# A change to a kernel

A Trainium2 kernel in Tile. Each change is traced through the code before it is run; then its result is given, and at the end why.

## The inputs

From the reference program:

~~~python
D_MODEL = 2048
BATCH = 1
SEQ = 256
DEPTH = 1
DEC_BATCH = 8
DEC_SEQ = 8
PAST_LEN = 2048
PAGE_SIZE = 128
D_MIX = D_MODEL
D_A = D_MIX // 2
A_HEADS = 8
A_EXPAND = 128
A_VDIM = D_A // A_HEADS
FORGET_DIM = A_HEADS * A_EXPAND
C_CONV = D_MIX - D_A
CONV_W = 31
CHUNK = 64
D_FF = 5632
MEM_LEN = 256
XA_HEADS = 4
XA_HDIM = 128
XA_DIM = XA_HEADS * XA_HDIM
D_IN = 2 * FORGET_DIM + 2 * D_A + 2 * C_CONV
EPS = 1e-6
FFN_RES = 0.5
kernel_name = 'hymba_hgrn2_conformer_macaron_step'
_drawn_inputs = setup_inputs
def setup_inputs(seed: int = 0) -> dict:
    key = jax.random.key(seed)
    ks = iter(jax.random.split(key, 48))
    def nrm(shape, scale):
        return scale * jax.random.normal(next(ks), shape, jnp.float32)
    def gain(shape):
        return 1.0 + nrm(shape, 0.05)
    return {
        'x_prompt': nrm((BATCH, SEQ, D_MODEL), 1.0),
        'x_sample': nrm((DEC_BATCH, DEC_SEQ, D_MODEL), 1.0),
        'mem_prompt': nrm((BATCH, MEM_LEN, D_MODEL), 1.0),
        'state_hgrn': nrm((DEPTH, DEC_BATCH, A_HEADS, A_EXPAND, A_VDIM), 0.1),
        'state_conv': nrm((DEPTH, DEC_BATCH, CONV_W - 1, C_CONV), 0.5),
        'cache_mem_k': nrm((DEPTH, DEC_BATCH, MEM_LEN, XA_HEADS, XA_HDIM), 1.0),
        'cache_mem_v': nrm((DEPTH, DEC_BATCH, MEM_LEN, XA_HEADS, XA_HDIM), 1.0),
        'norm_ffn1': gain((DEPTH, D_MODEL)),
        'ffn1_w_gate': nrm((DEPTH, D_MODEL, D_FF), D_MODEL ** -0.5),
        'ffn1_w_up': nrm((DEPTH, D_MODEL, D_FF), D_MODEL ** -0.5),
        'ffn1_w_down': nrm((DEPTH, D_FF, D_MODEL), D_FF ** -0.5),
        'norm_mix': gain((DEPTH, D_MODEL)),
        'w_in': nrm((DEPTH, D_MODEL, D_IN), D_MODEL ** -0.5),
        'hgrn_lb': nrm((DEPTH + 1, FORGET_DIM), 0.5),
        'hgrn_gnorm': gain((DEPTH, A_VDIM)),
        'conv_w': nrm((DEPTH, CONV_W, C_CONV), CONV_W ** -0.5),
        'conv_b': nrm((DEPTH, C_CONV), 0.02),
        'conv_ln_g': gain((DEPTH, C_CONV)),
        'conv_ln_b': nrm((DEPTH, C_CONV), 0.02),
        'w_out': nrm((DEPTH, D_MIX, D_MODEL), D_MIX ** -0.5),
        'norm_xattn': gain((DEPTH, D_MODEL)),
        'norm_mem': gain((DEPTH, D_MODEL)),
        'xattn_wq': nrm((DEPTH, D_MODEL, XA_DIM), D_MODEL ** -0.5),
        'xattn_wk': nrm((DEPTH, D_MODEL, XA_DIM), D_MODEL ** -0.5),
        'xattn_wv': nrm((DEPTH, D_MODEL, XA_DIM), D_MODEL ** -0.5),
        'xattn_wo': nrm((DEPTH, XA_DIM, D_MODEL), XA_DIM ** -0.5),
        'norm_ffn2': gain((DEPTH, D_MODEL)),
        'ffn2_w_gate': nrm((DEPTH, D_MODEL, D_FF), D_MODEL ** -0.5),
        'ffn2_w_up': nrm((DEPTH, D_MODEL, D_FF), D_MODEL ** -0.5),
        'ffn2_w_down': nrm((DEPTH, D_FF, D_MODEL), D_FF ** -0.5),
        'norm_final': gain((D_MODEL,)),
    }
def setup_inputs(seed=0):
    import zlib
    import numpy as np
    out = dict(_drawn_inputs(seed))
    spreads = {}
    factors = {'hgrn_gnorm': 3.158,
     'conv_b': 3.677,
     'conv_ln_b': 7.799,
     'norm_xattn': 8.0,
     'norm_ffn2': 3.359}
    for name, (base, spread) in spreads.items():
        noise = np.random.default_rng([zlib.crc32(name.encode()), seed]).standard_normal(out[name].shape)
        drawn = base * np.exp(spread * noise) if base else spread * noise
        out[name] = __import__('jax').numpy.asarray(drawn.astype(out[name].dtype))
    for name, factor in factors.items():
        out[name] = (out[name] * factor).astype(out[name].dtype)
    return out
~~~

## The kernel

This version passes the check below. Parts that the changes do not touch are left out, as marked.

~~~python
import contextlib
import dataclasses
import numpy as np
import concourse.bacc as bacc
import concourse.bass as bass
import concourse.tile as tile
from concourse import bass_utils, mybir
F32 = mybir.dt.float32
F32R = mybir.dt.float32r
U8 = mybir.dt.uint8
AF = mybir.ActivationFunctionType
ALU = mybir.AluOpType
AX = mybir.AxisListType
P = 128
DM = 2048
KT = DM // P
FF = 5632
FT = FF // P
NP = 256
NS = 64
T = NP + NS
NSEQ = 8
TS = 8
NH = 8
NC = 8
TAPS = 31
PAD = TAPS - 1
USEQ = PAD + TS
UW = PAD + NP + NSEQ * USEQ
XH = 4
MEM = 256
XCUTS = ((0, 1), (1, 2), (2, 4), (4, 6), (6, 8), (8, 12), (12, 16))
HEAD = 5
EPS = 1e-6
PARTS = [8, 8, 8, 8, 8, 4]
LEVELS = [(0, T), (1, T), (2, T), (4, T), (8, NP), (16, NP), (32, NP), (64, NP)]
V_NORM = {"ffn1": 0, "mix": 16, "xattn": 32, "mem": 48, "ffn2": 64, "final": 80}
V_LB = 96
V_GN = 112
V_CB = 113
V_LG = 121
V_LBIAS = 129
V_CW = 137
V_TOT = V_CW + TAPS * NC
G_TOT = 2 * 3 * FT + 8 + 48 + 16 + 4 + 4
CRATE = 1.5
HRATE = 1.2
OUTPARTS = [list(range(7)), list(range(8, 16)) + [7]]
def out_order():
    for part, tiles in enumerate(OUTPARTS):
        behind = 0 if part else 4
        order = [(n, kt) for n in range(behind) for kt in tiles[:-1]] + [(n, tiles[-1]) for n in range(behind)]
        order += [(n, kt) for n in range(behind, KT) for kt in tiles]
        for n, kt in order:
            yield n, kt, kt == tiles[0], kt == tiles[-1], part
def mixer_order():
    convs = [("c", i) for i in range(NC)]
    heads = [("h", i) for i in range(NH)]
    return convs[:1] + [p for pair in zip(convs[1:], heads) for p in pair] + heads[-1:]
def restride(ap, offset, dims):
    base = ap.ap
    return dataclasses.replace(ap, offset=ap.offset + offset, ap=[list(base[0])] + [list(d) for d in dims])
def hymba(tc, A, O):
    nc = tc.nc
    count = [0]
    def tl(pool, shape, dt, tag, bufs):
        count[0] += 1
        return pool.tile(shape, dt, tag=tag, name=f"{tag}_{count[0]}", bufs=bufs)
    def after(ins, first):
        tc.add_manual_dep(
            ins.ins,
            first.ins.name,
            mybir.DependencyInfo(mybir.DependencyClass.NoSync, mybir.DependencyReason.DATA),
            reason="accumulation",
        )
    with (
        tc.tile_pool(name="const", bufs=1) as cp,
        tc.tile_pool(name="main", bufs=1) as mp,
        tc.tile_pool(name="psum", bufs=1, space=bass.MemoryType.PSUM) as pp,
    ):
        def phase(name):
            return tc.tile_pool(name=name, bufs=1, reuse_waits="tile")
        def acc():
            return tl(pp, [P, 512], F32, "acc", 4)
        def sm():
            return tl(pp, [P, 512], F32, "sm", 4)
        vec = cp.tile([P, V_TOT], F32, name="vec")
        x0 = cp.tile([P, KT + T], F32, name="x0")
        xparts = [x0[:, KT:].unsqueeze(1)]
        for k0, k1 in XCUTS[1:]:
            xparts.append(cp.tile([P, k1 - k0, T], F32, name=f"x{k0}"))
        xs = [xp[:, k - k0, :] for (k0, k1), xp in zip(XCUTS, xparts) for k in range(k0, k1)]
        ones = cp.tile([P, P], F32, name="ones")
        ident = cp.tile([P, P], F32, name="ident")
        eps = cp.tile([P, 1], F32, name="eps")
        msk = cp.tile([P, len(LEVELS), T], U8, name="msk")
        vmask = cp.tile([P, 2], F32, name="vmask")
        sel = cp.tile([P, NS], F32, name="sel")
        at = [cp.tile([P, T], F32, name=f"at{i}") for i in range(2)]
        lb = cp.tile([P, NH], F32, name="lb")
        oml = cp.tile([P, NH], F32, name="oml")
        noml = cp.tile([P, NH], F32, name="noml")
        kT = cp.tile([P, XH, MEM], F32, name="kT")
        vM = cp.tile([P, 2, 512], F32, name="vM")
        rmem = []
        def norm(name, k):
            c = V_NORM[name] + k
            return vec[:, c : c + 1]
        def split(hi, lo, src):
            nc.scalar.copy(hi, src)
            nc.vector.tensor_tensor(lo, src, hi.bitcast(F32), ALU.subtract)
        def pair(tag, w=T):
            return (tl(mp, [P, w], F32R, tag + "h", 16), tl(mp, [P, w], F32R, tag + "l", 17 if tag == "h" else 16))
        fetched = [0]
        units = []
        upos = [0]
        ahead = [4]
        def load(cuts=(0, 1024), queue=nc.sync):
            raw = tl(mp, [P, 1024], F32, "raw", 3)
            g, u = divmod(fetched[0], 2)
            for a, b in zip(cuts, cuts[1:]):
                (nc.sync if a else queue).dma_start(raw[:, a:b], A["w"][g, :, u * 1024 + a : u * 1024 + b])
            fetched[0] += 1
            return raw
        def halves():
            units.append((tl(mp, [P, 1024], F32R, "whi", 4), tl(mp, [P, 1024], F32R, "wlo", 4)))
            return units[-1]
        early = []
        def fetch():
            with tc.high_priority():
                raw = early.pop(0) if early else load()
                split(*halves(), raw)
        def unit():
            while len(units) < 2 * G_TOT and len(units) < upos[0] + ahead[0]:
                fetch()
            u = units[upos[0]]
            units[upos[0]] = None
            upos[0] += 1
            return u
        queues = []
        def pump():
            for q in queues:
                q["due"] = q.get("due", 0) + q["rate"]
                while q["due"] >= 1:
                    q["due"] -= 1
                    while q["jobs"]:
                        try:
                            with tc.high_priority() if q.get("first") else contextlib.nullcontext():
                                next(q["jobs"][0])
                            break
                        except StopIteration:
                            q["jobs"].pop(0)
        def drain():
            while any(q["jobs"] for q in queues):
                pump()
            queues.clear()
        mms = [0]
        pace = [4]
        def tick(n):
            mms[0] += n
            if mms[0] >= pace[0]:
                mms[0] -= pace[0]
                pump()
        def mm3(out, w, kk, xh, xl, first, last):
            hi = w[0][:, kk * P : (kk + 1) * P]
            lo = w[1][:, kk * P : (kk + 1) * P]
            nc.tensor.matmul(out, hi, xh, start=first, stop=False)
            nc.tensor.matmul(out, hi, xl, start=False, stop=False)
            nc.tensor.matmul(out, lo, xh, start=False, stop=last)
            tick(1)
        def strip(xg, ps, between=None):
            for half in range(2):
                if half and between is not None:
                    between()
                w = unit()
                for kk in range(8):
                    k = half * 8 + kk
                    mm3(ps, w, kk, *xg[k], k == 0, k == KT - 1)
        def root(r, ps, n):
            v = tl(mp, [P, r.shape[-1]], F32, "sq", 2)
            a = sm()[:, : r.shape[-1]]
            nc.scalar.activation(r, ps, AF.Sqrt, bias=eps, scale=1.0 / n)
            nc.scalar.activation(v, ps, AF.Identity, bias=eps, scale=1.0 / n)
            nc.vector.reciprocal(r, r)
            nc.scalar.activation(a, r, AF.Square)
            nc.vector.scalar_tensor_tensor(a, v, -0.5, a, ALU.mult, ALU.mult)
            nc.vector.scalar_tensor_tensor(r, a, 1.5, r, ALU.add, ALU.mult)
        class Stat:
            def __init__(self, tail=False):
                self.n = 0
                self.tail = tail
            def add(self, x):
                if self.n == 0:
                    self.total = tl(mp, [P, T], F32, "ssq", 1)
                    nc.scalar.activation(self.total, x, AF.Square)
                else:
                    s = tl(mp, [P, T], F32, "sq", 2)
                    nc.scalar.activation(s, x, AF.Square)
                    if self.n < KT - 1 or not self.tail:
                        nc.vector.tensor_tensor(self.total, self.total, s, ALU.add)
                    else:
                        self.last = s
                self.n += 1
            def rstd(self):
                ps = sm()
                nc.tensor.matmul(ps[:, :T], ones, self.total, start=True, stop=not self.tail)
                if self.tail:
                    nc.tensor.matmul(ps[:, :T], ones, self.last, start=False, stop=True)
                r = tl(mp, [P, T], F32, "r", 1)
                root(r, ps[:, :T], DM)
                return r
        def scaled_split(k, name, gain=None):
            h, l = pair("xg")
            gain = norm(name, k) if gain is None else gain
            nc.scalar.activation(h, xs[k], AF.Copy, scale=gain)
            nc.vector.scalar_tensor_tensor(l, xs[k], gain, h.bitcast(F32), ALU.mult, ALU.subtract)
            return h, l
        def ffn(pool, xg, done, head, setup=None, close=None):
            def gate(pg, r):
                t = tl(pool, [P, T], F32, "fa", 2)
                nc.vector.tensor_tensor(t, pg[:, :T], r, ALU.mult)
                nc.scalar.activation(t, t, AF.Silu)
                nc.vector.tensor_tensor(t, t, r, ALU.mult)
                return t
            def up(pu, t):
                hp = pair("h")
                h = tl(pool, [P, T], F32, "fb", 2)
                nc.vector.tensor_tensor(h, pu[:, :T], t, ALU.mult)
                split(*hp, h)
                return hp
            for pi, np_ in enumerate(PARTS):
# ... lines 232 to 254 left out
                for n in range(KT):
# ... lines 256 to 258 left out
                    if last_part and n < 2:
# ... lines 260 to 264 left out
                        for m, ps in enumerate(late):
                            mm3(ps[:, :T], w, m * np_ + np_ - 1, *hs[np_ - 1], False, True)
                            nc.vector.scalar_tensor_tensor(xs[m], ps[:, :T], 0.5, xs[m], ALU.mult, ALU.add)
                            done(m)
# ... lines 269 to 276 left out
        def first_strips(xg):
            with tc.manual_schedule():
                nc.gpsimd.memset(ones, 1.0)
                nc.gpsimd.memset(eps, EPS)
                warm = sm()
                for _ in range(7):
                    nc.tensor.matmul(warm[:, :P], ones, ones, start=True, stop=True)
                table = cp.tile([P, 1], F32, name="table")
                nc.scalar.copy(table, eps)
                nc.sync.dma_start(x0, A["x"][:, : KT + T])
                def load_x(i, queue):
                    k0, k1 = XCUTS[i]
                    queue.dma_start(xparts[i].rearrange("p a b -> p (a b)"), A["x"][:, KT + k0 * T : KT + k1 * T])
# ... lines 290 to 297 left out
                def x_tile(k):
                    if k:
                        xg.append(scaled_split(k, "ffn1", x0[:, k : k + 1]))
                    else:
                        h, l = pair("xg")
                        gain = x0[:, :1]
                        nc.vector.tensor_scalar(h, xs[0], gain, None, ALU.mult)
                        nc.vector.scalar_tensor_tensor(l, xs[0], gain, h.bitcast(F32), ALU.mult, ALU.subtract)
                        xg.append((h, l))
                def square(k):
                    if k == 0:
                        sq.append(tl(mp, [P, T], F32, "ssq", 1))
                        nc.scalar.activation(sq[0], xs[0], AF.Square)
                    else:
                        q = tl(mp, [P, T], F32, "sq", 2)
                        nc.scalar.activation(q, xs[k], AF.Square)
                        nc.vector.tensor_tensor(sq[0], sq[0], q, ALU.add)
                def cast(u, a, b):
                    if a == 0:
                        halves()
                    hi, lo = units[u]
                    split(hi[:, a:b], lo[:, a:b], raws[u][:, a:b])
                    if b == 1024:
                        if fetched[0] < nblocks // 8 + 4:
                            raws.append(load())
                        if parts:
                            load_x(parts.pop(0), nc.sync)
                        if len(raws) == 8:
                            nc.sync.dma_start(vec, A["vec"])
# ... lines 327 to 332 left out
                for u in range(nblocks // 8 + 2):
                    step = 256 if u == 0 else 512 if u == 1 else 1024
                    for a in range(0, 1024, step):
                        work.append((u * 8 + a // P, 1, cast, (u, a, a + step)))
                work.sort(key=lambda z: z[:2])
                ps = [sm() for _ in range(2)] + [acc() for _ in range(HEAD - 2)]
                for i in range(nblocks):
                    while work and work[0][0] <= i + 8:
# ... lines 341 to 351 left out
                early.extend(raws[len(units) :])
                tot = sm()
                nc.tensor.matmul(tot[:, :T], ones, sq[0], start=True, stop=True)
                r = tl(mp, [P, T], F32, "r", 1)
                root(r, tot[:, :T], DM)
# ... lines 357 to 360 left out
        def setup(fp):
            nc.sync.dma_start(ident, A["ident"])
            nc.sync.dma_start(vmask, A["vmask"])
            nc.sync.dma_start(sel, A["sel"])
            for i0 in range(0, len(LEVELS), 3):
                i1 = min(i0 + 3, len(LEVELS))
                t = tl(fp, [P, 3, T], F32, "t4k", 2)
                nc.sync.dma_start(t[:, : i1 - i0], A["msk"][:, i0:i1, :])
                nc.vector.tensor_copy(msk[:, i0:i1, :], t[:, : i1 - i0])
            nc.gpsimd.memset(at[0], 0.0)
            nc.gpsimd.memset(at[1], 0.0)
            l0 = vec[:, V_LB : V_LB + NH]
            l1 = vec[:, V_LB + NH : V_LB + 2 * NH]
            lmax = cp.tile([P, NH], F32, name="lmax")
            le0 = cp.tile([P, NH], F32, name="le0")
            le1 = cp.tile([P, NH], F32, name="le1")
            nc.vector.tensor_tensor(lmax, l0, l1, ALU.max)
            nc.vector.tensor_tensor(le0, l0, lmax, ALU.subtract)
            nc.vector.tensor_tensor(le1, l1, lmax, ALU.subtract)
            nc.scalar.activation(le0, le0, AF.Exp)
            nc.scalar.activation(le1, le1, AF.Exp)
            nc.vector.tensor_tensor(le1, le0, le1, ALU.add)
            nc.vector.reciprocal(le1, le1)
            nc.vector.tensor_tensor(lb, le0, le1, ALU.mult)
            nc.vector.tensor_scalar(oml, lb, -1.0, 1.0, ALU.mult, ALU.add)
            nc.vector.tensor_scalar(noml, lb, 1.0, None, ALU.subtract)
            mtot = tl(fp, [P, 1024], F32, "mtot", 1)
            for g in range(4):
                m = fp.tile([P, 4, MEM], F32, name=f"mem{g}")
                mems.append(m)
                flat = m.rearrange("p a b -> p (a b)")
                nc.sync.dma_start(flat, A["mem"][:, g, :])
                if g == 0:
                    nc.scalar.activation(mtot, flat, AF.Square)
                else:
                    s = tl(fp, [P, 1024], F32, "t4k", 2)
                    nc.scalar.activation(s, flat, AF.Square)
                    nc.vector.tensor_tensor(mtot, mtot, s, ALU.add)
            nc.vector.tensor_tensor(mtot[:, :512], mtot[:, :512], mtot[:, 512:], ALU.add)
            nc.vector.tensor_tensor(mtot[:, :MEM], mtot[:, :MEM], mtot[:, MEM:512], ALU.add)
            ps = sm()
            nc.tensor.matmul(ps[:, :MEM], ones, mtot[:, :MEM], start=True, stop=True)
            rmem.append(fp.tile([P, MEM], F32, name="rmem"))
            root(rmem[0], ps[:, :MEM], DM)
        with phase("ffn1") as fp:
            stat1 = Stat(True)
            mpairs = []
            def mem_tiles(n):
                for k in range(len(mpairs), n):
                    mx = mems[k // 4][:, k % 4, :]
                    nc.vector.scalar_tensor_tensor(mx, mx, norm("mem", k), rmem[0], ALU.mult, ALU.mult)
                    mpairs.append(pair("h", MEM))
                    split(*mpairs[k], mx)
            order = contextlib.ExitStack()
            def close(n):
                if n == PARTS[-1]:
                    order.enter_context(tc.manual_schedule(engines={mybir.EngineType.PE}))
                else:
                    mem_tiles(3 * n)
            ffn(fp, [], lambda n: stat1.add(xs[n]), first_strips, setup, close)
            mem_tiles(KT)
            pv = [acc() for _ in range(4)]
            xg = []
            for k in range(KT):
                mh, ml = mpairs[k]
                w = unit()
                for mt in range(2):
                    a = slice(mt * P, (mt + 1) * P)
                    for i in range(2):
                        b = slice(i * 512, i * 512 + 512)
                        ps = pv[2 * i + mt]
                        nc.tensor.matmul(ps, mh[:, a], w[0][:, b], start=k == 0, stop=False)
                        nc.tensor.matmul(ps, mh[:, a], w[1][:, b], start=False, stop=False)
                        nc.tensor.matmul(ps, ml[:, a], w[0][:, b], start=False, stop=k == KT - 1)
                if k == 2:
                    r = stat1.rstd()
                    for n in range(KT):
                        t = tl(fp, [P, T], F32, "gt", 2)
                        nc.vector.scalar_tensor_tensor(t, xs[n], norm("mix", n), r, ALU.mult, ALU.mult)
                        hp = pair("xg")
                        split(*hp, t)
                        xg.append(hp)
            for mt in range(2):
                nc.scalar.copy(vM[:, mt, :], pv[mt])
            nc.sync.dma_start(O["mv"], vM)
            kM = tl(fp, [P, 2, 512], F32, "t4k", 2)
            for mt in range(2):
                nc.scalar.copy(kM[:, mt, :], pv[2 + mt])
            nc.sync.dma_start(O["mk"], kM)
            order.close()
        with phase("mixer") as wk:
            def tmp(tag, bufs=2, w=T):
                return tl(wk, [P, w], F32, tag, bufs)
            ones_r = wk.tile([P, P], F32R, name="ones_r")
            nc.scalar.copy(ones_r, ones)
            qpad = wk.tile([P, NSEQ, 32], F32, name="qpad")
            nc.gpsimd.memset(qpad, 0.0)
            qks = wk.tile([P, 2, P], F32, name="qks")
            nc.gpsimd.memset(qks, 0.0)
            kpad = qks[:, 1, :]
            vpad = wk.tile([P, P], F32, name="vpad")
            nc.gpsimd.memset(vpad, 0.0)
            dws = [None] * NC
            csum = []
            oc = [None] * KT
            def keys():
                for h in range(XH):
                    ps = sm()
                    for mt in range(2):
                        s = slice(mt * P, (mt + 1) * P)
                        nc.tensor.transpose(ps[:, s], kM[:, mt, h * P : (h + 1) * P], ident)
                    nc.scalar.copy(kT[:, h, :], ps[:, :MEM])
            def conv_in(c):
                u = tl(wk, [P, UW], F32, "u", 3)
                nc.gpsimd.memset(u[:, :PAD], 0.0)
                nc.sync.dma_start(u[:, PAD + NP :], A["conv"][c])
                pa, pb = acc(), acc()
                strip(xg, pa[:, :T])
                if c == 0:
                    keys()
                strip(xg, pb[:, :T])
                us = u[:, PAD + NP :].rearrange("p (s j) -> p s j", j=USEQ)
                sg = tmp("sg", 1)
                nc.scalar.activation(sg, pb[:, :T], AF.Sigmoid)
                nc.vector.tensor_tensor(u[:, PAD : PAD + NP], pa[:, :NP], sg[:, :NP], ALU.mult)
                nc.vector.tensor_tensor(
                    us[:, :, PAD:],
                    pa[:, NP:T].rearrange("p (s j) -> p s j", j=TS),
                    sg[:, NP:].rearrange("p (s j) -> p s j", j=TS),
                    ALU.mult,
                )
                nc.sync.dma_start(O["conv"][c], u[:, NP:])
                return u, us
            def conv_taps(c, u, us):
                dw = tl(mp, [P, T], F32, "hl", 17)
                ds = dw[:, NP:].rearrange("p (s j) -> p s j", j=TS)
                cb = vec[:, V_CB + c : V_CB + c + 1]
                c0 = V_CW + c * TAPS
                wide = restride(vec[:, c0 : c0 + TAPS], 0, [[0, 2], [0, TS], [1, TAPS]])
                for j in range(TAPS):
                    cw = vec[:, c0 + j : c0 + j + 1]
                    if j == 0:
                        nc.vector.tensor_scalar(dw[:, :NP], u[:, :NP], cw, cb, ALU.mult, ALU.add)
                    else:
                        nc.vector.scalar_tensor_tensor(dw[:, :NP], u[:, j : j + NP], cw, dw[:, :NP], ALU.mult, ALU.add)
                    if j % 8 == 7 or j == TAPS - 1:
                        g = j // 8
                        pr = tl(wk, [P, 2, TS, TAPS], F32, "taps", 1)
                        win = restride(us[:, 2 * g : 2 * g + 2, :], 0, [[USEQ, 2], [1, TS], [1, TAPS]])
                        nc.vector.tensor_tensor(pr, win, wide, ALU.mult)
                        yield
                        nc.vector.tensor_reduce(ds[:, 2 * g : 2 * g + 2, :], pr, AX.X, ALU.add)
                    yield
                nc.scalar.activation(dw[:, NP:], dw[:, NP:], AF.Identity, bias=cb)
                dws[c] = dw
                if c == 0:
                    csum.append(tmp("csum", 1))
                    nc.scalar.copy(csum[0], dw)
                else:
                    nc.vector.tensor_tensor(csum[0], csum[0], dw, ALU.add)
            def conv_norm():
                ps = sm()
                nc.tensor.matmul(ps[:, :T], ones, csum[0], start=True, stop=True)
                mu = tmp("mu", 1)
                nc.scalar.mul(mu, ps[:, :T], 1.0 / (NC * P))
                vs = tmp("csum", 1)
                yield
                for c in range(NC):
                    nc.vector.tensor_tensor(dws[c], dws[c], mu, ALU.subtract)
                    if c == 0:
                        nc.scalar.activation(vs, dws[c], AF.Square)
                    else:
                        s = tl(mp, [P, T], F32, "sq", 2)
                        nc.scalar.activation(s, dws[c], AF.Square)
                        nc.vector.tensor_tensor(vs, vs, s, ALU.add)
                    yield
                for _ in range(7):
                    yield
                ps = sm()
                nc.tensor.matmul(ps[:, :T], ones, vs, start=True, stop=True)
                rs = tmp("mu", 1)
                root(rs, ps[:, :T], NC * P)
                yield
                for c in range(NC):
                    nc.vector.tensor_tensor(dws[c], dws[c], rs, ALU.mult)
                    nc.scalar.activation(
                        dws[c],
                        dws[c],
                        AF.Silu,
                        bias=vec[:, V_LBIAS + c : V_LBIAS + c + 1],
                        scale=vec[:, V_LG + c : V_LG + c + 1],
                    )
                    oc[NH + c] = pair("h")
                    split(*oc[NH + c], dws[c])
                    yield
            def head_in(h):
                s0 = tl(wk, [P, NSEQ, P], F32, "t4", 3)
                nc.sync.dma_start(s0, A["s0"][h])
                pf = acc()
                strip(xg, pf[:, :T])
                f = tmp("f")
                nc.scalar.activation(f, pf[:, :T], AF.Sigmoid)
                qk = tl(wk, [P, 2 * T], F32, "qk", 2)
                q, k = qk[:, :T], qk[:, T:]
                nc.scalar.activation(k, f, AF.Identity, bias=oml[:, h : h + 1], scale=noml[:, h : h + 1])
                nc.scalar.activation(f, f, AF.Identity, bias=lb[:, h : h + 1], scale=oml[:, h : h + 1])
                pq = acc()
                strip(xg, pq[:, :T])
                nc.scalar.activation(q, pq[:, :T], AF.Silu)
                late = {}
                hq["jobs"].append(head(h, s0, f, qk, late))
                pi = acc()
                strip(xg, pi[:, :T])
                vT = tmp("vT")
                nc.scalar.copy(vT[:, :P], pi[:, :P])
                nc.scalar.copy(vT[:, P:NP], restride(pi, NP - 1, [[-1, P]]))
                nc.scalar.copy(vT[:, NP:], pi[:, NP:T])
                late["v"] = vT
                pg = acc()
                strip(xg, pg[:, :T])
                gt = tmp("gt")
                nc.scalar.activation(gt, pg[:, :T], AF.Silu)
                late["g"] = gt
            def spread(dst, src):
                nc.scalar.copy(restride(dst, 0, [[16, NSEQ], [1, TS]]), restride(src, 0, [[TS, NSEQ], [1, TS]]))
            def level_of(H):
                if H == 2:
                    return 8, [[16, NSEQ], [2, 2], [1, 2]], [[TS, NSEQ], [4, 2], [1, 2]]
                return (0 if H == 4 else 12), [[16, NSEQ], [1, 4]], [[TS, NSEQ], [1 if H == 4 else 2, 4]]
            def backwards(src, tag):
                out = tl(wk, [P, P], F32, tag, 1)
                nc.scalar.copy(out, restride(src, NP - 1, [[-1, P]]))
                return out
            def to_tokens(srcs, tag, bufs):
                ps = sm()
                n = len(srcs)
                for b, src in enumerate(srcs):
                    nc.tensor.transpose(ps[:, b * P : (b + 1) * P], src, ident)
                out = tl(wk, [P, n, P], F32, tag, bufs)
                nc.scalar.copy(out.rearrange("p a b -> p (a b)"), ps[:, : n * P])
                return out
            def head(h, s0, f, qk, late):
                q, k = qk[:, :T], qk[:, T:]
                a = at[h % 2]
                fall = tmp("fall", 2)
                fp = f
                foff = 0
                yield
                dh, dl = tl(wk, [P, T], F32R, "oh", 1), tl(wk, [P, T], F32R, "ol", 1)
                nc.vector.tensor_tensor(fall, q, k, ALU.mult)
                split(dh, dl, fall)
                yield
                for i, (H, w) in enumerate(LEVELS):
                    g = sm()
                    if H == 0:
                        nc.tensor.matmul(g[:, :T], ones_r, dh, start=True, stop=False)
                        nc.tensor.matmul(g[:, :T], ones_r, dl, start=False, stop=True)
                    else:
                        kc = tl(wk, [P, P], F32, "kc", 2)
                        for off, src in ((0, restride(k, 0, [[2 * H, P // 2 // H], [1, H]])),
                                         (H, restride(k, NP - 1 - H, [[-2 * H, P // 2 // H], [-1, H]]))):
                            nc.scalar.copy(restride(kc, off, [[2 * H, P // 2 // H], [1, H]]), src)
                        nc.tensor.matmul(
                            g[:, :P], kc, restride(q, H, [[2 * H, P // H], [1, H]]), start=True, stop=True
                        )
                        if w == T:
                            to, cols, toks = level_of(H)
                            nc.scalar.copy(restride(qks[:, 0, :], to, cols), restride(q, NP + H, toks))
                            nc.scalar.copy(restride(kpad, to, cols), restride(k, NP, toks))
                        if H == 8:
                            nc.tensor.matmul(g[:, P:NP], kpad, qks[:, 0, :], start=True, stop=True)
                    if H == 0:
                        nc.vector.tensor_tensor(q, q, f, ALU.mult)
                    else:
                        nb = w // (2 * H)
                        dst = restride(qk, H, [[T - H, 2], [2 * H, nb], [1, H]])
                        mul = restride(fp, 0, [[1, 2], [2, nb], [0, H]])
                        nc.vector.tensor_tensor(dst, dst, mul, ALU.mult)
                        nf = fall[:, foff : foff + nb]
                        nc.vector.tensor_tensor(nf, restride(fp, 0, [[2, nb]]), restride(fp, 1, [[2, nb]]), ALU.mult)
                        if H == 4:
                            f8 = foff + NP // 8
                        fp = nf
                        foff += nb
                    if H == 0:
                        nc.vector.copy_predicated(a, msk[:, i, :], g[:, :T])
                    else:
                        nc.vector.copy_predicated(
                            *(restride(z, H, [[2 * H, P // H], [1, H]]) for z in (a, msk[:, i, :])),
                            g[:, :P].rearrange("p (a b) -> p a b", b=H),
                        )
                    if H == 8:
                        for j in (1, 2, 3):
                            to, cols, toks = level_of(LEVELS[j][0])
                            nc.vector.copy_predicated(
                                *(restride(z, NP + LEVELS[j][0], toks) for z in (a, msk[:, j, :])), restride(g, P + to, cols)
                            )
                    yield
                    yield
                f128 = foff - NP // P
                nc.scalar.copy(
                    restride(qpad.rearrange("p a b -> p (a b)"), 0, [[64, 4], [40, 2], [1, TS]]),
                    restride(q, NP, [[2 * TS, 4], [TS, 2], [1, TS]]),
                )
                spread(kpad, k[:, NP:])
                ket = to_tokens((k[:, :P], backwards(k, "kb"), kpad), "ket", 1)
                yield
                v = late["v"]
                spread(vpad, v[:, NP:])
                for H in (1, 2):
                    to, cols, toks = level_of(H)
                    nc.scalar.copy(restride(vpad, to, cols), restride(v, NP, toks))
                vt = to_tokens((v[:, :P], v[:, P:NP], vpad), "vt", 2)
                vm = tl(wk, [P, 2, P], F32, "vm", 1)
                def masked():
                    for i in range(2):
                        nc.scalar.activation(vm[:, i, :], vt[:, 2, :], AF.Copy, scale=vmask[:, i : i + 1])
                def scaled():
                    for i in range(NSEQ):
                        nc.scalar.activation(s0[:, i, :], s0[:, i, :], AF.Copy, scale=fall[:, f8 + i : f8 + i + 1])
                if h < NH - 1:
                    masked()
                yield
                px = sm()
                for i2 in range(2):
                    for c in range(4):
                        i = 2 * c + i2
                        rows = slice(32 * c, 32 * c + 32)
                        nc.tensor.matmul(
                            px[rows, :P],
                            qpad[:, i, :],
                            s0[:, i, :],
                            start=i2 == 0,
                            stop=i2 == 1,
                            tile_position=(0, 32 * c),
                        )
                xi = tl(wk, [P, P], F32, "xi", 1)
                nc.scalar.copy(xi, px[:, :P])
                yield
                if h == NH - 1:
                    yield
                po = sm()
                first = nc.tensor.matmul(po[:, :P], vt[:, 0, :], a[:, :P], start=True, stop=False, skip_group_check=True)
                def more(*args):
                    after(nc.tensor.matmul(*args, start=False, stop=True, skip_group_check=True), first)
                more(po[:, P:NP], vt[:, 1, :], a[:, P:NP])
                more(po[:, NP:T], vt[:, 2, :], a[:, NP:])
                more(po[:, NP:T], xi, sel)
                yield
                if h < NH - 1:
                    scaled()
                pu = sm()
                st = tl(wk, [P, 2, P], F32, "st", 1)
                for b in range(2):
                    nc.tensor.matmul(pu[:, b * P : (b + 1) * P], ket[:, b, :], vt[:, b, :], start=True, stop=True)
                yield
                nc.vector.tensor_copy(st[:, 0, :], pu[:, :P])
                nc.vector.scalar_tensor_tensor(
                    st[:, 1, :], st[:, 0, :], fall[:, f128 + 1 : f128 + 2], pu[:, P:NP], ALU.mult, ALU.add
                )
                nc.sync.dma_start(O["sp"][h], st[:, 1, :])
                if h == NH - 1:
                    masked()
                    scaled()
                yield
                more(po[:, P:NP], st[:, 0, :], q[:, P:NP])
                yield
                o2 = tmp("vT")
                nc.scalar.activation(o2, po[:, :T], AF.Square)
                pn = [sm()[:, : 2 * P], sm()[:, : 2 * P], sm()[:, : 2 * P], acc()[:, : 2 * P]]
                for c in range(4):
                    rows = slice(32 * c, 32 * c + 32)
                    nc.tensor.matmul(
                        pn[c],
                        ket[rows, 2, :],
                        vm[rows].rearrange("p a b -> p (a b)"),
                        start=True,
                        stop=True,
                        tile_position=(32 * c, 0),
                    )
                for c in range(4):
# ... lines 742 to 747 left out
                yield
                ps = sm()
                nc.tensor.matmul(ps[:, :T], ones_r, oh, start=True, stop=False)
                nc.tensor.matmul(ps[:, :T], ones_r, ol, start=False, stop=True)
                root(o2, ps[:, :T], P)
                yield
# ... lines 754 to 760 left out
            for kind, i in mixer_order():
                if kind == "c":
                    cq["jobs"].append(conv_taps(i, *conv_in(i)))
                    if i == NC - 1:
                        cq["jobs"].append(conv_norm())
                else:
                    head_in(i)
            while len(hq["jobs"]) > 1:
                pump()
            order = contextlib.ExitStack()
            order.enter_context(tc.manual_schedule(engines={mybir.EngineType.PE}))
            hq["first"] = True
            stat = Stat(True)
            xg = []
            open_ = {}
# ... lines 776 to 789 left out
        with phase("xattn") as ap:
# ... lines 791 to 795 left out
            pm = ap.tile([P, 1024], F32, name="pm")
            nc.gpsimd.memset(pm, 0.0)
            for h in range(XH):
                qm = ap.tile([P, NSEQ, 32], F32, name=f"qm{h}")
# ... lines 800 to 802 left out
            def load_kv(name, j):
                for g in range(4):
                    t = tl(ap, [P, 1024], F32, "kv", 8)
                    nc.sync.dma_start(t, A[name][j, g])
                    kv[name, j, g] = t
            def exps(ps, out, n, sums):
                mx = tl(ap, [P, n], F32, f"mx{n}", 2)
                nc.vector.tensor_reduce(mx, ps, AX.X, ALU.max)
                nc.vector.tensor_scalar(mx, mx, -scale, None, ALU.mult)
                for j in range(n):
                    nc.scalar.activation(
                        out[:, j, :], ps[:, j, :], AF.Exp, bias=mx[:, j : j + 1], scale=scale, accum_out=sums[:, j : j + 1]
                    )
                nc.vector.reciprocal(sums, sums)
            def qstrip(h):
                ps = acc()
                strip(xg, ps[:, :T], (lambda: roots.append(stat.rstd())) if h == 0 else None)
                q = tl(ap, [P, T], F32, "q", XH)
                nc.vector.tensor_tensor(q, ps[:, :T], roots[0], ALU.mult)
                nc.gpsimd.tensor_copy(
                    restride(qms[h].rearrange("p a b -> p (a b)"), 0, [[128, 2], [40, 4], [1, TS]]),
                    restride(q, NP, [[32, 2], [TS, 4], [1, TS]]),
                )
                qs.append(q)
                os_.append(pair("h"))
            def attend(h):
                for _ in range(5 if h == 0 else 2):
                    yield
                ps = sm()
                for j in range(2):
                    nc.tensor.matmul(
                        ps[:, j * 256 : (j + 1) * 256], qs[h][:, j * P : (j + 1) * P], kT[:, h, :], start=True, stop=True
                    )
                pr = tl(ap, [P, 2, MEM], F32, "pr", 2)
# ... lines 837 to 841 left out
                yield
                pt = sm()
                for mc in range(2):
                    for j in range(2):
# ... lines 846 to 850 left out
                yield
                po = sm()
                for mc in range(2):
                    nc.tensor.matmul(
# ... lines 855 to 857 left out
            def attend_sample(j):
                yield
                yield
                ps = sm()
                for i4 in range(4):
                    for c in range(4):
                        h, i = 2 * j + c // 2, (c % 2) * 4 + i4
                        nc.tensor.matmul(
# ... lines 866 to 869 left out
                            stop=i4 == 3,
                            tile_position=(0, c * 32),
                        )
                pr = tl(ap, [P, 1, MEM], F32, "prs", 2)
# ... lines 874 to 876 left out
                yield
                pt = sm()
                for mc in range(2):
                    nc.tensor.transpose(pt[:, mc * P : (mc + 1) * P], pr[:, 0, mc * P : (mc + 1) * P], ident)
                nc.vector.tensor_copy(
                    restride(pm, 0, [[P, 8], [40, 4], [1, TS]]), pt[:, :256].rearrange("p (a b c) -> p a b c", a=8, b=4)
                )
                yield
                po = sm()
                for mc in range(2):
                    for i4 in range(4):
                        for c in range(4):
# ... lines 889 to 891 left out
                            nc.tensor.matmul(
# ... lines 893 to 896 left out
                                stop=mc == 1 and i4 == 3,
                                tile_position=(0, c * 32),
                            )
                on = tl(ap, [P, P], F32, "on", 1)
                nc.vector.tensor_scalar(on, po[:, :P], sums, None, ALU.mult)
                yield
                pt = sm()
                nc.tensor.transpose(pt[:, :P], on, ident)
                for c in range(2):
# ... lines 906 to 930 left out
        with phase("ffn2") as fp:
            stat, stat1 = Stat(), Stat(True)
            def head(xg):
                pg, pu = acc(), acc()
                strip(xg, pg[:, :T])
                for k in range(KT):
                    stat.add(xs[k])
                strip(xg, pu[:, :T])
                return stat.rstd(), [(pg, pu)]
            def last(n):
                stat1.add(xs[n])
                if n < KT - 1:
                    nc.scalar.activation(xs[n], xs[n], AF.Copy, scale=norm("final", n))
                if n == 1:
                    warm = cp.tile([P, 1], F32, name="warm")
                    nc.scalar.activation(warm, stat1.total[:, :1], AF.Sqrt)
            ffn(fp, xg, last, head=head)
            blocks = (0, P, T - P)
            ps = sm()
            first = None
            for src in (stat1.total, stat1.last):
                for b, t0 in enumerate(blocks):
                    ins = nc.tensor.matmul(
# ... lines 954 to 956 left out
                        start=first is None,
                        stop=True,
                        skip_group_check=True,
                    )
                    if first is None:
                        first = ins
                    else:
                        after(ins, first)
            small = [tl(fp, [P, 3], F32, "small", 3) for i in range(3)]
# ... lines 966 to 972 left out
            nc.vector.scalar_tensor_tensor(s, q, 1.5, s, ALU.add, ALU.mult)
            warm = sm()
            for _ in range(5):
                nc.tensor.matmul(warm[:, :P], stat1.last[:, :P], ident, start=True, stop=True)
            pr = sm()
            for b, cols in enumerate((slice(0, P), slice(0, P), slice(P - NS, P))):
                nc.tensor.matmul(
                    pr[:, blocks[b] + cols.start : blocks[b] + P], s[:, b : b + 1].to_broadcast([P, P]), ident[:, cols], start=True, stop=True
                )
            order = (0, *range(3, len(XCUTS))[::-1], 2, 1)
# ... lines 983 to 986 left out
def strips(w):
    k, n = w.shape
    a = w.reshape(k // P, P, n // P, P).transpose(2, 1, 0, 3)
    return a.reshape(n // P, P, k)
def downs(w):
    out = []
    f0 = 0
    for np_ in PARTS:
        a = w[f0 * P : (f0 + np_) * P].reshape(np_, P, KT, P).transpose(2, 1, 0, 3)
        g = 16 // np_
        a = a.reshape(KT // g, g, P, np_ * P).transpose(0, 2, 1, 3)
        out.append(a.reshape(KT // g, P, 2048))
        f0 += np_
    return out
# ... lines 1001 to 1014 left out
def pack(i):
# ... lines 1016 to 1020 left out
    for kind, j in mixer_order():
        cols = (32 + j, 40 + j) if kind == "c" else (8 + j, j, 16 + j, 24 + j)
        groups += [win[c : c + 1] for c in cols]
    wout = strips(f["w_out"][0])
# ... lines 1025 to 1036 left out
    def cols(v):
        return v.reshape(-1, P).T
# ... lines 1039 to 1049 left out
    msk = np.zeros((P, len(LEVELS), T), np.float32)
    rows = np.arange(P)[:, None]
    for t0 in (0, P, NP):
        n = min(P, T - t0)
        s = rows if t0 == 0 else NP - 1 - rows
        t = t0 + np.arange(n)[None, :]
        for j, (H, wd) in enumerate(LEVELS):
            if t0 >= wd:
                continue
            if t0 == NP:
                r, of = rows % 16, (rows // 16 == (t - NP) // TS)
                key = {0: r, 4: r, 2: np.array([0, 1, 4, 5])[r % 4], 1: 2 * (r % 4)}[H]
                lo, n_ = {0: (0, 8), 4: (0, 4), 2: (8, 4), 1: (12, 4)}[H]
                u = t % TS
                m = (key == u) if H == 0 else (key // (2 * H) == u // (2 * H)) & (u % (2 * H) >= H)
                m = m & of & (r >= lo) & (r < lo + n_)
            elif H == 0:
                m = s == t
            else:
                m = (s // (2 * H) == t // (2 * H)) & (s % (2 * H) < H) & (t % (2 * H) >= H)
            msk[:, j, t0 : t0 + n] = m
# ... lines 1071 to 1091 left out
OUTS = {
# ... lines 1093 to 1099 left out
def kernel(**inputs):
    arrays = {"in_" + k: v for k, v in pack(inputs).items()}
    nc = bacc.Bacc("TRN2", target_bir_lowering=False, num_devices=1, dynamic_dma_scratch_size=1024)
    A = {
        k[3:]: nc.dram_tensor(k, v.shape, mybir.dt.from_np(v.dtype), kind="ExternalInput").ap()
        for k, v in arrays.items()
    }
    O = {k: nc.dram_tensor("out_" + k, s, F32, kind="ExternalOutput").ap() for k, s in OUTS.items()}
# ... lines 1108 to 1125 left out
~~~

## The check

Each version is built for the chip and then run in the instruction-level simulator with its race detector on. The run must end, and the outputs must be finite and agree with the reference within bounds. A version can fail by a data race, a semaphore race, a deadlock, NaN or inf, wrong values, a read of memory that it has not written, or a refusal by the build. The simulator fills memory that was never written with NaN and refuses most reads of bytes that still belong to an earlier tile. Tile gives a tile its slot at its first write; tiles of one tag take their slots in the order in which the code first writes them, while other ready work may be reordered; a deadlock over slots is found when the kernel is built.

## Change 1, to the kernel above

~~~diff
--- before.py
+++ after.py
@@ -460,6 +460,8 @@
             kpad = qks[:, 1, :]
             vpad = wk.tile([P, P], F32, name="vpad")
             nc.gpsimd.memset(vpad, 0.0)
+            scores = sm()
+            nc.vector.memset(scores, 0.0)
             dws = [None] * NC
             csum = []
             oc = [None] * KT
@@ -611,8 +613,9 @@
                 split(dh, dl, fall)
                 yield
                 for i, (H, w) in enumerate(LEVELS):
-                    g = sm()
+                    g = scores[:, i % 2 * 256 : i % 2 * 256 + 256]
                     if H == 0:
+                        g = sm()
                         nc.tensor.matmul(g[:, :T], ones_r, dh, start=True, stop=False)
                         nc.tensor.matmul(g[:, :T], ones_r, dl, start=False, stop=True)
                     else:
@@ -620,15 +623,33 @@
                         for off, src in ((0, restride(k, 0, [[2 * H, P // 2 // H], [1, H]])),
                                          (H, restride(k, NP - 1 - H, [[-2 * H, P // 2 // H], [-1, H]]))):
                             nc.scalar.copy(restride(kc, off, [[2 * H, P // 2 // H], [1, H]]), src)
-                        nc.tensor.matmul(
-                            g[:, :P], kc, restride(q, H, [[2 * H, P // H], [1, H]]), start=True, stop=True
-                        )
+                        for c in range(4):
+                            if H >= 32:
+                                n = 2 * H if H == 32 else P
+                                b = c // 2 if H == 64 else (0, 3, 1, 2)[c]
+                                qc, gc = [n * b + H, [[1, H]]], [H * b, [[1, H]]]
+                            else:
+                                qc = [32 * c + H, [[224 - 64 * c, 2], [2 * H, 16 // H], [1, H]]]
+                                gc = [16 * c, [[112 - 32 * c, 2], [H, 16 // H], [1, H]]]
+                            rows = slice(32 * c, 32 * c + 32)
+                            nc.tensor.matmul(
+                                restride(g[rows], *gc), kc[:, rows], restride(q, *qc), start=True, stop=True, tile_position=(0, 32 * c)
+                            )
                         if w == T:
                             to, cols, toks = level_of(H)
                             nc.scalar.copy(restride(qks[:, 0, :], to, cols), restride(q, NP + H, toks))
                             nc.scalar.copy(restride(kpad, to, cols), restride(k, NP, toks))
                         if H == 8:
-                            nc.tensor.matmul(g[:, P:NP], kpad, qks[:, 0, :], start=True, stop=True)
+                            for c in range(4):
+                                rows = slice(32 * c, 32 * c + 32)
+                                nc.tensor.matmul(
+                                    g[rows, P + 32 * c : P + 32 * c + 32],
+                                    kpad[:, rows],
+                                    qks[:, 0, rows],
+                                    start=True,
+                                    stop=True,
+                                    tile_position=(0, 32 * c),
+                                )
                     if H == 0:
                         nc.vector.tensor_tensor(q, q, f, ALU.mult)
                     else:
~~~

### Trace

1. The diff, hunk by hunk.
- Hunk 1 adds `scores = sm()`, a [128, 512] fp32 PSUM tile of tag "sm" (4 slots, one bank each), and `nc.vector.memset(scores, 0.0)`, at the start of the mixer phase.
- Hunk 2 makes `g` the 256-column half `i % 2` of `scores` for H > 0, and a fresh `sm()` for H == 0.
- Hunk 3a splits the score matmul into four column tiles `tile_position=(0, 32 * c)`, with `kc[:, rows]`, strided `q` and strided `g[rows]`.
- Hunk 3b splits the H == 8 sample matmul into four 32 × 32 diagonal blocks.

2. The memset. VectorE may write PSUM in a 4-byte dtype, and fp32 is one. It covers all 512 columns on 128 partitions, so every later read of `g` finds written bytes. This write also gives `scores` its slot, which it keeps until the last `copy_predicated` of head 7. Tag "sm" has 3 free slots through the mixer.

3. Do three slots suffice inside `head`? After the levels: `to_tokens` takes one slot twice and frees it at the copy; `px` frees at `nc.scalar.copy(xi, px[:, :P])`; `pu` frees after the two VectorE ops on `st`. `po` is first written by `first` and read by `nc.scalar.activation(o2, po[:, :T], AF.Square)`. Then comes `pn = [sm()..., sm()..., sm()..., acc()...]`.
- The squares in `o2` feed `oh`, `ol` and `root(o2, ps[:, :T], P)`, so `o2` ends as a reciprocal root. The unsquared output exists only in `po` among the printed lines.
- Lines 742 to 747 and 754 to 760 are left out, so the last read of `po` and the readers of `pn` are not printed.
- Case A, `po` lives to the final scaling: held are `scores`, `po`, `pn[0]`, `pn[1]`, which is 4. The matmul into `pn[2]` waits for a release.

4. Who releases for `pn[2]`? All four `pn` matmuls are traced before the second `for c in range(4):` loop. `pn[c]` holds `ket[rows]` times the masked values for sequences 2c and 2c+1, and each is written by its own matmul alone. A reader of `pn[0]` depends on that matmul and on `s0` from `scaled()`, not on `pn[2]`. Tile may reorder ready work, so the reader of `pn[0]` runs on its own engine while PE holds `pn[2]`; its slot then frees. For heads 0 to 6 no manual order applies. For head 7, `tc.manual_schedule(engines={mybir.EngineType.PE})` fixes PE alone: should PE stall at `pn[2]`, the reader, on VectorE or ScalarE since PE cannot read PSUM, needs nothing from later PE work in the printed lines. Such a stall is a delay.

5. The later points. `ps = sm()` and `a = sm()` in `root` are at worst held together with `po` and `scores`: at most 4 of 4 once the `pn` tiles are gone, which fits. `conv_norm` runs interleaved and calls `root` too; between two yields it writes `ps` and `a` and reads both, so across a yield it holds nothing ("mu" is copied before its yield). With only `po` and `scores` held it needs at most 2 and has 2. First writes of one tag follow code order, so head h+1 cannot take a slot early. `stat.rstd()` is printed only in the xattn phase, after `scores` is free.

6. Layout of the old product. Row r of `kc`, block B = r // 2H: the first H rows are forward keys B·2H + j, the next H rows are keys 255 − H − 2HB − j, the lower half of block 256/2H − 1 − B. Column m of `g[:, :P]` is query H + 2H·(m // H) + m % H. The mask keeps same-block pairs only.

7. H < 32, tile c. Forward keys lie in tokens 32c..32c+31; backward keys lie in 224 − 32c..255 − 32c. `qc` starts at 32c + H, and the step 224 − 64c moves to 224 − 32c + H. `gc` starts at 16c and steps to 112 − 16c, which is (224 − 32c)/2.
- H = 1, c = 0: queries 1, 3, ..., 31 into columns 0..15, then 225..255 into 112..127.
- H = 4, c = 2: steps 96... corrected: 224 − 128 = 96 and 112 − 64 = 48; but the target is 224 − 64 = 160 from 64, a step of 96, and 80 from 32, a step of 48. Both agree.
- H = 16, c = 3: 224 − 192 = 32 moves 96 to 128; 112 − 96 = 16 moves 48 to 64. All steps are positive, N = 32 on both sides, the largest query index is 255.

8. H = 32: n = 64. Rows 0-31 are block 0, rows 32-63 are tokens 223..192 (block 3), rows 64-95 block 1, rows 96-127 tokens 159..128 (block 2). That is `(0, 3, 1, 2)`. Query 64b + 32, columns 32b: matching. H = 64: rows 0-63 are tokens 0..63, rows 64-127 are 191..128, so b = c // 2; queries 128b + 64, columns 64b, 64 wide. Every masked-in element is freshly written.

9. Sample blocks at H == 8 (i = 4, half 0). The mask has `rows // 16 == (t - NP) // TS`, and `level_of` puts sequence s at columns 16s onward. Rows 32c..32c+31 are sequences 2c, 2c+1, whose columns are P + 32c..P + 32c + 31. `restride(g, P + to, cols)` reaches at most 128 + 112 + 15 = 255, inside the half. Off-diagonal elements are zero from the memset and masked out.

10. Accumulation bits. Every new matmul has `start=True, stop=True`. The Trainium skill, "PSUM — Partial Sum Buffer", states that such a matmul clears bits, not data, over its bank and quadrants, then overwrites its own elements. No group is open in `scores`, so a clear harms nothing, and the other half keeps its data. Stale scores from two levels back are finite and fall where the mask is 0.

11. Bank conflicts. Both halves share one bank. A VectorE read of half 1 and a PE write of half 0 would collide if they overlapped; Tile serializes any same-bank pair of two engines within one tensor, and `scores` is one tensor. That order follows trace order: matmuls of level i, `copy_predicated`, matmuls of level i+1, so it forms no cycle. The four writes are column tiles into disjoint quadrants, which the same page allows in one bank; the output starts at partition 32c, equal to the tile column. Heads run one after another through `q["jobs"][0]`, so no two heads interleave levels.

12. Operand legality. For H < 32 the moving `q` has a partition dim plus three free dims, against two before, and the PSUM output three, against one before; the Trainium skill, "SBUF — State Buffer", describes a 4-D operand layout, every step stays within the partition, and counts match. `copy_predicated` takes one PSUM input as before.

13. Weighing. No fault is certain. The indices agree for every level, the memset covers unwritten reads, and the bank is ordered by Tile. The riskiest point is the slot count: with `scores` held, the third `sm()` in `pn = [...]` must wait for a reader of `pn[0]`, which depends on its own matmul and on `s0` from `scaled()`, not on `pn[2]`. A slot deadlock is the possible fault if the unprinted readers are tied otherwise. The riskiest new read, `g[:, :P]` over partly written columns, is closed by `nc.vector.memset(scores, 0.0)`. The forecast is a pass.

Verdict before the run: it passes the check (chance of passing: 66 in 100).

### Result

The version passed the check.

## Why change 1 passed

A near version read memory that it had not written, or went out of bounds:

~~~text
RuntimeError: Attempt to read data for psum tensor sm_1446_10022 (id: 208) accessed memory that's potentially conflicting with
  - sm_1388_9578 (line 68, 
~~~

From that version to this one:

~~~diff
--- before.py
+++ after.py
@@ -461,4 +461,6 @@
             vpad = wk.tile([P, P], F32, name="vpad")
             nc.gpsimd.memset(vpad, 0.0)
+            scores = sm()
+            nc.vector.memset(scores, 0.0)
             dws = [None] * NC
             csum = []
@@ -612,6 +614,7 @@
                 yield
                 for i, (H, w) in enumerate(LEVELS):
-                    g = sm()
+                    g = scores[:, i % 2 * 256 : i % 2 * 256 + 256]
                     if H == 0:
+                        g = sm()
                         nc.tensor.matmul(g[:, :T], ones_r, dh, start=True, stop=False)
                         nc.tensor.matmul(g[:, :T], ones_r, dl, start=False, stop=True)
~~~

The place most open to failure was the read in `nc.vector.copy_predicated`. After the split, each column tile writes 32 columns of its quadrant for H ≤ 32 and 64 for H = 64, while the predicated copy reads all of `g[:, :P]`, 128 columns on 128 partitions. The H == 8 sample blocks likewise fill only 32 × 32 diagonals.

The simulator's stated rule, matched by the message, is that most reads of bytes still belonging to an earlier tile are refused; it states no exception for elements that a mask leaves out. The near version kept `g = sm()` per level, so the unwritten part of the slot still belonged to a previous "sm" tile: the read of `sm_1446_10022` conflicted with `sm_1388_9578`. The message as printed does not name the reader, but the differing lines change only `g`, and `g` is read only by the `copy_predicated` calls. In the original kernel one matmul wrote all of `g[:, :P]`.

`scores = sm()` with `nc.vector.memset(scores, 0.0)` writes all 512 columns once under the name that is later read. Leftover values are zeros or older finite scores where the mask is 0. H == 0 keeps its own `sm()`, since T = 320 exceeds a 256-column half. The held slot leaves three for "sm", and the build found no deadlock. Behaviour on the chip: not run.

The trace in hindsight. Steps 2 and 13 decided it: `nc.vector.memset(scores, 0.0)` covers the read of the partly written `g[:, :P]`. One detail of step 5 is false: `stat.rstd()` is printed not only in the xattn phase but also in `head` of the ffn2 phase; that too runs after `scores` is free, so the slot count is unchanged.

Steps 3 and 4 rested on left-out lines (the readers of `pn` and the last read of `po`), and step 5 on `stat.rstd()` not standing in the left-out mixer lines. Steps 11 and 12 assumed builder behaviour.

The result settles, for the build and simulator only, that three free "sm" slots cause no deadlock, that three free dims on the moving `q` are accepted, and that the shared bank raises no race.

To carry over. When a full-width matmul is split into column tiles that write only the blocks a mask selects, compare the bytes the later `copy_predicated` reads with the bytes written under that tile's name. If a long-lived zeroed PSUM tile fills the gap, recount the tag's free slots at its busiest point.
